# A change to a kernel

A Trainium2 kernel in raw Bass. Each change is traced through the code before it is run; then its result is given, and at the end why.

## The inputs

From the reference program:

~~~python
D_MODEL = 1024
BATCH = 1
SEQ = 256
DEPTH = 2
N_MIXERS = 2
N_SSM_LAYERS = (DEPTH + 1) // 2
N_ATTN_LAYERS = DEPTH // 2
SSM_WIDTH = D_MODEL
SSM_GROUP = 16
SSM_GROUPS = SSM_WIDTH // SSM_GROUP
SSM_STATE = 64
DT_MIN = 1e-3
DT_MAX = 1e-1
HEAD_DIM = 128
N_HEADS = D_MODEL // HEAD_DIM
ATTN_WIDTH = N_HEADS * HEAD_DIM
ROT_DIM = HEAD_DIM // 4
ROPE_THETA = 500000.0
MOBA_BLOCK = 256
MOBA_TOPK = 3
Q_CHUNK = 128
NORM_EPS = 1e-6
MLA_HEADS = 8
MLA_NOPE = 64
MLA_ROPE = 32
MLA_V = 64
MLA_Q_RANK = 256
MLA_KV_RANK = 128
Q_BLOCK = 128
CONV_CH = 512
CONV_WIDTH = 31
RET_HEADS = 4
RET_DK = 128
RET_DV = 256
RET_CHUNK = 128
FFN_HIDDEN = -(-8 * D_MODEL // (3 * 256)) * 256
N_BRANCH = 3
ROPE_BASE = 10000.0
EPS = 1e-6
IN_SPLITS = (MLA_Q_RANK, MLA_KV_RANK, MLA_ROPE, 2 * CONV_CH,
             RET_HEADS * RET_DK, RET_HEADS * RET_DK, RET_HEADS * RET_DV, RET_HEADS * RET_DV,
             N_BRANCH * D_MODEL)
_drawn_inputs = setup_inputs
def setup_inputs(seed=0):
    out = dict(first_inputs(seed))
    for name, value in second_inputs(seed + 1).items():
        if name != "x":
            out[name + "_2"] = value
    return out
def setup_inputs(seed=0):
    import zlib
    import numpy as np
    out = dict(_drawn_inputs(seed))
    spreads = {}
    factors = {'norm_g': 3.538,
     'ssm_a_re': 43.493,
     'ssm_b_glu': 8.0,
     'attn_q_gain': 8.0,
     'attn_k_gain': 8.0,
     'ln_ffn_post_2': 16.783,
     'mla_q_norm_2': 21.819,
     'mla_kv_norm_2': 8.0,
     'conv_ln_g_2': 22.512,
     'conv_ln_b_2': 23.856,
     'ret_gn_g_2': 27.552,
     'ln_mix_post_2': 8.0,
     'ln_ffn_pre_2': 3.658,
     'conv_b_dw_2': 8.0,
     'ret_decay_logits_2': 29.72}
    for name, (base, spread) in spreads.items():
        noise = np.random.default_rng([zlib.crc32(name.encode()), seed]).standard_normal(out[name].shape)
        drawn = base * np.exp(spread * noise) if base else spread * noise
        out[name] = __import__('jax').numpy.asarray(drawn.astype(out[name].dtype))
    for name, factor in factors.items():
        out[name] = (out[name] * factor).astype(out[name].dtype)
    return out
~~~

## The kernel

This version passes the check below. Parts that the changes do not touch are left out, as marked.

~~~python
import math
from contextlib import ExitStack
import numpy as np
import concourse.bass as bass
from concourse import mybir
F32 = mybir.dt.float32
F32R = mybir.dt.float32r
I32 = mybir.dt.int32
ALU = mybir.AluOpType
ACT = mybir.ActivationFunctionType
AX = mybir.AxisListType.X
P = 128
SEQ = 256
TT = SEQ // P
# ... lines 15 to 20 left out
Q = GROUPS // 2
PARTS = 4
PQ = Q // PARTS
PCOLS = D // PARTS
# ... lines 25 to 28 left out
DEPTH2 = 2
MLA_H, NOPE, ROPE, MV = 8, 64, 32, 64
MQK = NOPE + ROPE
QR, KVR = 256, 128
# ... lines 33 to 43 left out
WHOLE = 16
# ... lines 45 to 48 left out
def weight_plan():
    chunks = []
    def add(name, n, width, ktiles):
        slots = [(k, min(2, ktiles - k)) for k in range(0, ktiles, 2)]
        for i in range(n):
            chunks.append((f"{name}{i}", width, slots))
    add("ssm_in.", 4, 512, DT)
    add("glu.", 2, 512, DT)
    add("ssm_out.", 2, 512, DT)
    for i in ATTN_ORDER:
        chunks.append((f"attn_in.{i}", 512, [(k, 2) for k in range(0, DT, 2)]))
    add("attn_out.", 2, 512, DT)
# ... lines 61 to 70 stand in the diff
        add(f"L{l}.ret_o.", 2, 512, DT)
        add(f"L{l}.conv_o.", 2, 512, 4)
        add(f"L{l}.out.", 2, 512, DT)
        add(f"L{l}.ffn.", HID // FCH, 2 * FCH, DT)
        add(f"L{l}.down.", 2, 512, HT)
    slot, off, table, slots = 0, 0, {}, []
    for c, (name, width, parts) in enumerate(chunks):
        table[name] = dict(index=c, width=width, first=slot, n=len(parts))
        for k, nk in parts:
# ... lines 80 to 84 left out
    half = dim // 2
# ... lines 86 to 89 left out
CAUSAL = P + SEQ
# ... lines 91 to 99 left out
def shape_constants():
# ... lines 101 to 112 left out
    base = np.float32(10000.0)
# ... lines 114 to 128 left out
def build(nc, stream, consts, x_in, ssm_ab, ssm_ldt, ssm_bc, rows, qk_gain, positions, decay, conv_p, lat_gain, out):
    table, slots, _ = weight_plan()
    NS = len(slots)
# ... lines 132 to 139 left out
    tiled = ["glu.0", "glu.1", "ssm_out.1", "attn_out.0", "attn_out.1"] + [f"L{l}.{n}.1" for l in range(DEPTH2) for n in ("conv_o", "out", "down")]
# ... lines 141 to 143 left out
    ctx = ExitStack()
    with ctx:
        def sb(name, shape, dt=F32, scope=None):
            return (scope or ctx).enter_context(nc.sbuf_tensor(name, shape, dt))
# ... lines 148 to 154 stand in the diff
            bcq = sb("ssm_by_pair", [P, 4, Q, GROUP], F32, s0)
        with ExitStack() as s0:
            raw = sb("weights_raw", [P, R, SLOT], F32, s0)
        w_lo = sb("weights_lo", [P, R, SLOT], F32R)
        with ExitStack() as s0:
            c_alt = sb("c_mats_alt", [P, 4, PQ, SUB * GROUP], F32, s0)
# ... lines 161 to 167 stand in the diff
            p = n % R0 if n < WHOLE else min(range(R + R_MORE * more), key=lambda p: last_in.get(p, -1))
            place.append(p)
            if n >= WHOLE:
                last_in[p] = n
        loads = [place[:n + 1].count(place[n]) for n in range(NS)]
        before = [max((m for m in range(n) if place[m] == place[n]), default=None) for n in range(NS)]
        for a in begins:
            for p in range(R, R + R_MORE):
                n = min(n for n in range(a + R, NS) if place[n] == p)
                before[n] = max(a, before[n] or 0)
        def high(n, cols):
            return w_hi[:, place[n], cols] if place[n] < R else hi_more[:, place[n] - R, cols]
        def whole(n, cols):
# ... lines 181 to 186 stand in the diff
        hT = sb("h_T", [P, TT, D])
        gains = sb("gains", [P, 2, D])
        junk = sb("junk", [P, D])
# ... lines 190 to 202 left out
        with ExitStack() as s1:
# ... lines 204 to 207 left out
            par = sb("ssm_par", [P, 20, Q], F32, s1)
# ... lines 209 to 256 left out
        with ExitStack() as s4:
# ... lines 258 to 262 left out
            c_hi, c_lo = mo_hi, mo_lo
# ... lines 264 to 271 left out
            gates = sb("gates_T", [P, 3, TT, D], F32, s4)
            with ExitStack() as s5:
                cT = sb("lat_T", [P, TT, QR + KVR + ROPE], F32, s5)
# ... lines 275 to 289 stand in the diff
                r_s = sb("r_scores_T", [P, 2, TT, SEQ], F32, s6)
            with ExitStack() as s6:
                sb("conv_rows_offset", [P, 56], F32, s6)
# ... lines 293 to 302 left out
        acc = [[ctx.enter_context(nc.psum_tensor(f"acc{p}{t}", [P, 512], F32)) for t in range(TT)] for p in range(2)]
        turned_bank = [ctx.enter_context(nc.psum_tensor(f"turned{i}", [P, 512], F32)) for i in range(2)]
        mixed_bank = [ctx.enter_context(nc.psum_tensor(f"mixed{i}", [P, 512], F32)) for i in range(2)]
        consts_in, ssm_in = sem("consts_in"), sem("ssm_in")
# ... lines 307 to 322 left out
        hi_made = sem("weights_hi_made")
        lo_made = sem("weights_lo_made")
# ... lines 325 to 399 left out
        mla_copied = sem("mla_copied")
# ... lines 401 to 453 left out
        def split_name(name):
            layer = int(name[1]) if name[0] == "L" else 0
            kind = name.split(".", 1)[1] if name[0] == "L" else name
            base = kind.rstrip("0123456789")
            return layer, base, int(kind[len(base):])
        def reader_of(name, t):
            l, kind, i = split_name(name)
            n = 2 * i + t + 1
            return {
                "ssm_in.": (u_copied, n) if i < 2 else (z_silu, n - 4),
                "glu.": ((glu_biased, 2 * t + i + 1) if name[0] != "L" else
                         (conv_a_copied, 2 * l + t + 1) if i == 0 else (conv_tanh_made, 2 * l + t + 1)),
# ... lines 466 to 473 stand in the diff
                "mla_o.": (mla_weighed, 4 * l + n), "conv_o.": (conv_weighed, 4 * l + n),
                "ret_o.": (ret_weighed, 4 * l + n),
                "out.": (mix_scaled, 4 * l + n), "down.": (ffn_scaled, 4 * l + n),
                "ffn.": (ffn0_hid, TT * l + t + 1) if i == 0 else (ffn_gated if t == 0 else ffn_hid, FFN_F * l + i),
            }[kind]
# ... lines 479 to 518 left out
        def _(pe):
            pos = 0
            acc_user = [None, None]
            mix_user = [None, None]
            def whole_slot(s, par, first, last, tiles=range(TT)):
                pe.wait_ge(raw_in[place[pos]], landed(pos))
                w = s["width"]
                for t in tiles:
                    if first and acc_user[par]:
                        who, value = reader_of(acc_user[par], t)
                        pe.wait_ge(who, value)
                    for kk in range(s["nk"]):
                        k = s["k"] + kk
                        i = pe.matmul(acc[par][t][:, 0:w], f0[:, k, t * P:(t + 1) * P], whole(pos, slice(kk * w, (kk + 1) * w)),
                                      start=first and kk == 0, stop=last and kk == s["nk"] - 1)
                return i
            def wait_turned(n):
                if n > DT // 2:
                    pe.wait_ge(turned_lo, n - DT // 2)
# ... lines 538 to 547 stand in the diff
                    return h2_hi, h2_lo, 0
                if ".conv_o." in chunk:
                    return cf_hi, cf_lo, 0
# ... lines 551 to 564 stand in the diff
                        o = acc[par][m // 2][:, (m % 2) * SEQ:(m % 2 + 1) * SEQ]
# ... lines 566 to 571 stand in the diff
                c = table[s["chunk"]]
                par, w = c["par"], s["width"]
                hi, lo, k0 = f_tiles(s["chunk"])
                first, last = at == c["start"], at == c["end"] - 1
                if t == 0:
                    pe.wait_ge(lo_made, at + 1 - WHOLE)
                if first and acc_user[par]:
                    who, value = reader_of(acc_user[par], t)
                    pe.wait_ge(who, value)
                for kk in range(s["nk"]):
                    k = k0 + s["k"] + kk
                    wh, wl = (f(at, slice(kk * w, (kk + 1) * w)) for f in (high, low))
                    xh, xl = (f[:, k, t * P:(t + 1) * P] for f in (hi, lo))
# ... lines 585 to 589 left out
            def run(n):
                nonlocal pos
                for _ in range(n):
                    s = slots[pos]
                    c = table[s["chunk"]]
                    par = c["par"]
                    first, last = pos == c["start"], pos == c["end"] - 1
                    if pos < WHOLE:
# ... lines 598 to 605 stand in the diff
                    i.then_inc(slot_used, 1)
                    acc_user[par] = s["chunk"]
                    pos += 1
# ... lines 609 to 644 left out
            def turn(name, ktiles, src, ready, feeds=False, behind=1, begin=0):
# ... lines 646 to 653 left out
                for k in range(begin, ktiles, 2):
# ... lines 655 to 658 left out
                    for t in range(TT):
                        who, value = ready(t, k)
                        pe.wait_ge(who, value)
# ... lines 662 to 833 left out
            def heads(tag, n_heads, dk, src_q, src_k, qk, probs, probs_t, base, masked, roped, gap, product, ahead=()):
                for i in range(n_heads + 1):
# ... lines 836 to 852 left out
                    if i < n_heads:
                        pe.wait_ge(qk_copied, done + 1)
                        b = mix(f"{tag}.s{i}", *((scores_masked, done + 1) if masked else (probs_made, 2 * done + 2)))
                        for qt in range(TT):
                            cols = (slice(0, P), slice(P, CAUSAL))[qt] if masked else slice(qt * SEQ, (qt + 1) * SEQ)
# ... lines 858 to 868 left out
            def attn_gap():
                if slots[pos]["chunk"].startswith("attn_out."):
                    pe.wait_ge(attn_lo, slots[pos]["k"] // 2 + 1)
# ... lines 872 to 883 left out
            for l in range(DEPTH2):
# ... lines 885 to 895 left out
                def turned_rope():
                    pe.wait_ge(mla_roped, 2 * TT * (l + 1))
                    b = mix(f"L{l}.mla.qr", qk_copied, HEADS + 2 * l + 1)
                    for n in range(2):
                        for t in range(TT):
                            x = pe.transpose(b[:, n * SEQ + t * P:n * SEQ + (t + 1) * P],
                                             mq[:, t, 4 * n:4 * n + 4, :].rearrange("p h d -> p (h d)"), ident)
                    x.then_inc(mixed, 1)
                    b = mix(f"L{l}.mla.kr", qk_copied, HEADS + 2 * l + 2)
                    for t in range(TT):
# ... lines 906 to 912 stand in the diff
                    for qt in range(TT):
                        for e in range(2):
                            rows_ = slice(NOPE * e, NOPE * (e + 1))
                            pe.matmul(b[e][:, qt * SEQ:(qt + 1) * SEQ], qn[rows_, pair, qt * P:(qt + 1) * P], kn[rows_, pair, :],
# ... lines 917 to 924 left out
                def turned_probs(pair):
                    pe.wait_ge(probs_scaled, 2 * (HEADS + MLA_H * l + 2 * pair + 2))
                    wait_turned(len(turn_at))
                    for e in range(2):
                        probs_at[f"L{l}.{2 * pair + e}"] = pos
                        for qt in range(TT):
                            for kt in range(TT):
                                n = 2 * kt + qt
# ... lines 933 to 939 stand in the diff
                    wait_turned(n - 1)
                    for kt in range(TT):
                        for e in range(2):
                            x = pe.matmul(turned_bank[n % 2][MV * e:MV * (e + 1), 0:SEQ], mv[:, kt, 2 * pair + e, :],
# ... lines 944 to 1053 left out
        def _(sp):
# ... lines 1055 to 1068 left out
            def y_to_rows(qd):
# ... lines 1070 to 1072 left out
                cols = slice(qd * PCOLS, (qd + 1) * PCOLS)
# ... lines 1074 to 1079 left out
            for s, d in enumerate(slots):
                n = d["nk"] * d["width"]
                if s < DT // 2:
                    cols = slice(s * 2 * P, (s + 1) * 2 * P)
                    sp.dma_start(xT[:, :, cols], x_in[:, :, cols]).then_inc(x_in4[s], 16)
# ... lines 1085 to 1099 left out
                sp.dma_start(whole(s, slice(0, n)), src).then_inc(*loaded(s))
            for t in range(TT):
                for h, e in enumerate(halves):
                    sp.wait_ge(x_normed, 8 * DEPTH2 - 3 + 2 * t + h)
# ... lines 1104 to 1106 left out
        def _(act):
            pos = 0
            def make_hi(s):
                n = slots[s]["nk"] * slots[s]["width"]
                if s < WHOLE:
                    return
# ... lines 1113 to 1119 stand in the diff
                splits(p + AHEAD)
                act.wait_ge(mixed, n + 1)
                return mixed_bank[n % 2]
# ... lines 1123 to 1128 left out
            def turn_hi(name, dst, ktiles, scale=1.0, k0=0, begin=0, ahead=AHEAD):
                for k in range(begin, ktiles, 2):
# ... lines 1131 to 1133 left out
                    nk = min(2, ktiles - k)
                    act.activation(dst[:, k0 + k:k0 + k + nk, :], turned_bank[n % 2][:, 0:nk * SEQ].rearrange("p (k t) -> p k t", t=SEQ),
                                   ACT.Copy, scale=scale).then_inc(turned_hi, 1)
# ... lines 1137 to 1145 left out
            def norm_square(name, t, half, ready, value):
                act.wait_ge(ready, value)
# ... lines 1148 to 1150 left out
            def tile_hi(name, t, half, scale=1.0, ahead=AHEAD):
# ... lines 1152 to 1154 left out
                act.activation(f_hi[:, 4 * half:4 * half + 4, t * P:(t + 1) * P],
                               turned_bank[n % 2][:, :].rearrange("p (k t) -> p k t", t=P),
                               ACT.Copy, scale=scale).then_inc(turned_hi, 1)
            def evac(name, tiles=range(TT)):
                l, kind, i = split_name(name)
                cols = slice(i * 512, (i + 1) * 512)
                odd = slice((i % 2) * 512, (i % 2 + 1) * 512)
                who = [reader_of(name, t) for t in range(TT)]
                if kind in ("ssm_out.", "attn_out.", "mla_o.", "conv_o.", "ret_o.") or (kind == "ret." and i < 2):
                    return
                for t in tiles:
                    b = bank_of(act, name, t)
                    read, value = who[t][0], who[t][1]
                    if kind == "ssm_in." and i < 2:
                        act.wait_ge(norm_roots, 1)
                        act.activation(uT[:, t, cols], b, ACT.Copy, scale=stats_of("hn", 6)[:, 2 + t:3 + t]).then_inc(read, 1)
                        act.wait_ge(read, value)
                        act.dma_start(u_scr[2 * JB * i:2 * JB * (i + 1), t * P:(t + 1) * P, :].rearrange("j p d -> p j d"),
                                      uT[:, t, cols].rearrange("p (j d) -> p j d", d=GB * GROUP)).then_inc(u_stored[i], 16)
# ... lines 1174 to 1176 left out
                    elif kind == "attn_in." and i < 4:
# ... lines 1178 to 1180 left out
                        act.activation(sq[:, t, :], b, ACT.Square).then_inc(read, 1)
                    elif kind == "attn_in." and i < 6:
                        act.activation(vT[:, t, odd], b, ACT.Copy).then_inc(read, 1)
                    elif kind == "attn_in.":
                        act.activation(z_heads(i, t), b, ACT.Tanh, scale=0.5).then_inc(attn_z_tanh, 1)
                    elif kind == "lat.":
                        a = stats_of(f"L{l}.lat", 8)
                        act.activation(cT[:, t, :], b, ACT.Copy).then_inc(read, 1)
                        act.wait_ge(read, value)
                        squares(cT[:, t, 0:QR], a[:, t:t + 1], lat_sums, 4 * l + 2 * t + 1)
                        squares(cT[:, t, QR:QR + KVR], a[:, 2 + t:3 + t], lat_sums, 4 * l + 2 * t + 2)
                    elif kind == "glu." and i == 0:
# ... lines 1193 to 1203 stand in the diff
                    elif kind == "ret.":
                        act.activation(ret_g[:, t, odd], b, ACT.Tanh, scale=0.5).then_inc(ret_g_tanh, 1)
                    elif kind == "gate.":
                        act.activation(gates[:, i // 2, t, odd], b, ACT.Tanh, scale=0.5).then_inc(read, 1)
# ... lines 1208 to 1223 left out
            act.dma_start(ab[:, :, :], ssm_ab).then_inc(ssm_in, 16)
# ... lines 1225 to 1244 left out
            act.activation(par[:, 2, :], par[:, 0, :], ACT.Exp).then_inc(ssm_mag, 1)
            act.activation(par[:, 13, :], par[:, 0, :], ACT.Exp, scale=float(SUB)).then_inc(ssm_mag, 1)
            act.wait_ge(angles, 1)
            act.activation(par[:, 3:5, :].rearrange("p a q -> p (a q)"), ang_w[:, 2 * Q:4 * Q], ACT.Sin).then_inc(sines, 1)
# ... lines 1249 to 1259 left out
            act.activation(minus_pi[:, :, :], pw[:, 1, 1:SUB + 1, :], ACT.Copy, scale=-1.0).then_inc(minus_powers_made, 1)
# ... lines 1261 to 1276 left out
            def turned_b(qd, n):
# ... lines 1278 to 1280 left out
                act.activation(b_mat_T[:, n // 2, 4 * (n % 2):4 * (n % 2) + 4, :], b[:, :].rearrange("p (q c) -> p q c", c=P),
                               ACT.Copy).then_inc(b_T_copied, 1)
# ... lines 1283 to 1482 left out
            for l in range(DEPTH2):
# ... lines 1484 to 1564 left out
                for h in range(RH):
                    b = take(f"L{l}.ro{h}")
                    o = (rqT, rkT)[h // 2][:, :, (h % 2) * RDV:(h % 2 + 1) * RDV]
                    act.activation(o, b[:, :].rearrange("p (t e) -> p t e", t=TT), ACT.Copy).then_inc(ret_o_copied, 1)
# ... lines 1569 to 1586 left out
                act.activation(cf_hi[:, :, :].rearrange("p k t -> p (k t)"), flat, ACT.Copy, scale=0.5).then_inc(conv_hi, 1)
# ... lines 1588 to 1593 left out
                for c in range(HT // 2 + 1):
                    if c < HT // 2:
                        run(4)
                    if c == 1:
                        act.activation(h2_hi[:, 0:2, :].rearrange("p k t -> p (k t)"), take(f"L{l}.f0")[:, :],
                                       ACT.Copy, scale=0.5).then_inc(hid_hi, 1)
                    elif c > 1:
                        act.wait_ge(ffn_hid, FFN_F * l + c - 1)
                        act.activation(h2_hi[:, 2 * c - 2:2 * c, :].rearrange("p k t -> p (k t)"), ffn_h[:, (c - 1) % 2, :],
                                       ACT.Copy, scale=0.5).then_inc(hid_hi, 1)
# ... lines 1604 to 1609 left out
        def _(dve):
            count = Count()
            pos = 0
            def make_lo(s):
                n = slots[s]["nk"] * slots[s]["width"]
# ... lines 1615 to 1622 stand in the diff
                splits(p + AHEAD)
                dve.wait_ge(mixed, n + 1)
                return mixed_bank[n % 2]
# ... lines 1626 to 1631 left out
            def turn_lo(name, hi, lo, ktiles, scale=1.0, k0=0, begin=0, ahead=AHEAD):
                for k in range(begin, ktiles, 2):
# ... lines 1634 to 1636 left out
                    nk = min(2, ktiles - k)
                    dve.scalar_tensor_tensor(out=lo[:, k0 + k:k0 + k + nk, :].rearrange("p k t -> p (k t)"),
                                             in0=turned_bank[n % 2][:, 0:nk * SEQ], scalar=scale,
                                             in1=hi[:, k0 + k:k0 + k + nk, :].rearrange("p k t -> p (k t)").bitcast(F32),
                                             op0=ALU.mult, op1=ALU.subtract).then_inc(turned_lo, 1)
# ... lines 1642 to 1647 left out
            def cmul(o_r, o_i, a_r, a_i, b_r, b_i, w):
# ... lines 1649 to 1653 left out
                tt(o_r, w[0], w[1], ALU.subtract).then_inc(dve_steps, count())
# ... lines 1655 to 1662 left out
            def tile_lo(name, t, half, scale=1.0, ahead=AHEAD):
# ... lines 1664 to 1667 left out
                stt(f_lo[part], turned_bank[n % 2][:, :].rearrange("p (k t) -> p k t", t=P), scale,
                    f_hi[part].bitcast(F32), ALU.mult, ALU.subtract).then_inc(turned_lo, 1)
            def evac(name, tiles=range(TT)):
                l, kind, i = split_name(name)
                cols = slice(i * 512, (i + 1) * 512)
                odd = slice((i % 2) * 512, (i % 2 + 1) * 512)
                who = [reader_of(name, t) for t in range(TT)]
                if kind == "attn_in." and i < 4:
                    qk_sums(i)
                    if i % 2 == 0:
                        splits(table[name]["end"] + AHEAD + 1)
                        qk_norm(i)
                        splits(table[name]["end"] + AHEAD + 2)
                        qk_rope(i)
                    return
# ... lines 1683 to 1692 stand in the diff
                for t in tiles:
                    b = bank_of(dve, name, t)
                    read = who[t][0]
                    if kind == "ssm_in.":
                        dve.wait_ge(z_tanh, 2 * (i - 2) + t + 1)
                        stt(zT[:, t, odd], zT[:, t, odd], 1.0, b, ALU.add).then_inc(read, 1)
                    elif kind in ("ssm_out.", "attn_out."):
                        tt(xT[:, t, cols], b, xT[:, t, cols], ALU.add).then_inc(read, 1)
                    elif kind == "attn_in.":
                        dve.wait_ge(attn_z_tanh, 2 * (i - 6) + t + 1)
                        stt(z_heads(i, t), z_heads(i, t), 1.0, b, ALU.add).then_inc(read, 1)
# ... lines 1704 to 1708 left out
                    elif kind == "ret.":
                        dve.wait_ge(ret_g_tanh, 4 * l + 2 * (i - 4) + t + 1)
                        stt(ret_g[:, t, odd], ret_g[:, t, odd], 1.0, b, ALU.add).then_inc(read, 1)
                    elif kind == "mla_o.":
                        stt(gates[:, 0, t, cols], gates[:, 0, t, cols], 1.0, b, ALU.add).then_inc(read, 1)
                    elif kind in ("conv_o.", "ret_o."):
                        n = 1 if kind == "conv_o." else 2
                        stt(gates[:, n, t, cols], gates[:, n, t, cols], 1.0, b, ALU.add).then_inc(read, 1)
                        dve.wait_ge(read, who[t][1])
# ... lines 1718 to 1722 left out
                    elif kind in ("out.", "down."):
                        dve.wait_ge(post_sums, 8 * l + (kind == "down.") * 4 + 2 * i + t + 1)
                        g = gain_row(dve, f"L{l}.mix_post" if kind == "out." else f"L{l}.ffn_post")
                        tt(hT[:, t, cols], b, g[:, cols], ALU.mult).then_inc(read, 1)
                    elif kind == "ffn." and i == 0:
# ... lines 1728 to 1731 left out
                        tt(ffn_h[:, 0, part], ffn_t[:, 0, part], b[:, FCH:2 * FCH], ALU.mult).then_inc(read, 1)
                    elif kind == "ffn." and t == 0:
                        dve.wait_ge(ffn_tanh, FFN_F * l + i)
                        stt(ffn_t[:, i % 2, :], ffn_t[:, i % 2, :], 1.0, b, ALU.add).then_inc(read, 1)
                    elif kind == "ffn.":
                        dve.wait_ge(ffn_gated, FFN_F * l + i)
                        tt(ffn_h[:, i % 2, :], ffn_t[:, i % 2, :], b, ALU.mult).then_inc(read, 1)
# ... lines 1739 to 1743 left out
            def reduced(ang, turns_w, both):
# ... lines 1745 to 1748 left out
                ts(turns_w, turns_w, ROUND, ROUND, ALU.add, ALU.subtract).then_inc(dve_steps, count())
# ... lines 1750 to 1976 left out
            def y_gated(part):
# ... lines 1978 to 1980 left out
                cols = slice(part * PCOLS, (part + 1) * PCOLS)
# ... lines 1982 to 2041 left out
            def post_normed_tail(name, l, kind, gain):
                nonlocal pos
                last = f"L{l}.{kind}1"
# ... lines 2045 to 2100 left out
            def heads(tag, n_heads, stt_, base, masked, gap, extra, out):
                for i in range(n_heads + 1):
                    gap(i, 0)
                    if i < n_heads:
# ... lines 2105 to 2107 left out
                        if masked:
                            src = a_s[:, i % 2, :]
                            stt(src, b[:, 0:CAUSAL], HD ** -0.5, const[:, C_MASK:C_COS1], ALU.mult, ALU.add).then_inc(scores_masked, 1)
                            dve.wait_ge(scores_masked, base + i + 1)
                            dve.tensor_reduce(m[:, 0:1], src[:, 0:P], AX, ALU.max, negate=True)
                            dve.tensor_reduce(m[:, 1:2], src[:, P:CAUSAL], AX, ALU.max, negate=True).then_inc(max_found, 1)
                        else:
                            dve.tensor_reduce(m[:, 0:2], sc, AX, ALU.max, negate=True).then_inc(dve_steps, count())
                            dve.wait_ge(dve_steps, count.n)
                            ts(m[:, 6:8], m[:, 0:2], MQK ** -0.5, None, ALU.mult).then_inc(max_found, 1)
                    extra(i, 0)
                    if i < n_heads:
                        dve.wait_ge(probs_made, 2 * (base + i + 1))
# ... lines 2121 to 2127 left out
            def attn_lo_of(a, n, made):
                dve.wait_ge(attn_hi, made)
                flat = [x[:, a:a + n, :].rearrange("p h q -> p (h q)") for x in (ao_lo, gF, ao_hi)]
                stt(flat[0], flat[1], 0.5, flat[2].bitcast(F32), ALU.mult, ALU.subtract).then_inc(attn_lo, 1)
# ... lines 2132 to 2182 left out
            def latent(l):
                a = stats_of(f"L{l}.lat", 8)
                dve.wait_ge(lat_roots, l + 1)
                dve.wait_ge(layer_params_in, 48 * (l + 1))
                for t in range(TT):
# ... lines 2188 to 2194 stand in the diff
                    c, s = (mla_rot[:, k, t, :].unsqueeze(1).broadcast_to([P, MLA_H, half]) for k in range(2))
                    x1, x2 = mq[:, t, :, 0:half], mq[:, t, :, half:ROPE]
                    w = [rope_w[:, k, :, :] for k in range(4)]
# ... lines 2198 to 2204 left out
                    tt(x1, w[0], w[1], ALU.subtract).then_inc(dve_steps, count())
                    tt(x2, w[2], w[3], ALU.add).then_inc(mla_roped, 1)
                for t in range(TT):
# ... lines 2208 to 2217 left out
                    tt(mk[:, t, :, 0:half], every[0], every[1], ALU.subtract).then_inc(dve_steps, count())
                    tt(mk[:, t, :, half:ROPE], every[2], every[3], ALU.add).then_inc(mla_roped, 1)
            def ret_rope(l, i, t, b, read):
# ... lines 2221 to 2231 left out
                tt(w[3], v[:, :, 0:half], s, ALU.mult).then_inc(read, 1)
                dve.wait_ge(read, 4 * l + 2 * i + t + 1)
                tt(o[:, :, 0:half], w[0], w[1], ALU.subtract).then_inc(dve_steps, count())
# ... lines 2235 to 2379 left out
        def _(pool):
# ... lines 2381 to 2409 left out
            def squared_turn(o, x, done=None):
# ... lines 2411 to 2415 left out
                last = pool.tensor_scalar(o[:, 1, :], par[:, 14, :], 2.0, None, ALU.mult)
# ... lines 2417 to 2463 left out
            for l in range(DEPTH2):
# ... lines 2465 to 2467 left out
                pool.dma_start(latp[:, 0:QR], lat_gain[l, 0:QR].partition_broadcast(P)).then_inc(layer_params_in, 16)
                pool.dma_start(latp[:, QR:QR + KVR], lat_gain[l, QR:QR + KVR].partition_broadcast(P)).then_inc(layer_params_in, 16)
# ... lines 2470 to 2473 left out
                pool.tensor_scalar(a[:, 4:6], a[:, 0:2], 1.0 / QR, EPS, ALU.mult, ALU.add).then_inc(pool_steps, count())
                pool.tensor_scalar(a[:, 6:8], a[:, 2:4], 1.0 / KVR, EPS, ALU.mult, ALU.add).then_inc(pool_steps, count())
# ... lines 2476 to 2509 left out
def lay_out(inputs):
    a = {k: np.asarray(v) for k, v in inputs.items()}
    table, slots, total = weight_plan()
    def weights(name):
        l, kind = (int(name[1]), name.split(".", 1)[1]) if name[0] == "L" else (0, name)
        base = kind.rstrip("0123456789")
# ... lines 2516 to 2525 left out
        if base == "glu.":
            return w_in[:, lat:lat + conv][:, c]
        if base == "ret.":
# ... lines 2529 to 2548 stand in the diff
        if s["chunk"] != last:
            last = s["chunk"]
            block = weights(last)
        rows = block[s["k"] * P:(s["k"] + s["nk"]) * P]
# ... lines 2553 to 2591 left out
~~~

## The check

Each version is built for the chip and then run in the instruction-level simulator with its race detector on. The run must end, and the outputs must be finite and agree with the reference within bounds. A version can fail by a data race, a semaphore race, a deadlock, NaN or inf, wrong values, a read of memory that it has not written, or a refusal by the build. The simulator fills memory that was never written with NaN and refuses most reads of bytes that still belong to an earlier tile.

## Change 1, to the kernel above

~~~diff
--- before.py
+++ after.py
@@ -61,10 +61,8 @@
     for l in range(DEPTH2):
         add(f"L{l}.lat.", 1, QR + KVR + ROPE, DT)
         add(f"L{l}.glu.", 2, 512, DT)
-        add(f"L{l}.uqn.", 1, MLA_H * NOPE, QR // P)
-        add(f"L{l}.uqr.", 1, MLA_H * ROPE, QR // P)
-        add(f"L{l}.ukn.", 1, MLA_H * NOPE, KVR // P)
-        add(f"L{l}.ukv.", 1, MLA_H * MV, KVR // P)
+        add(f"L{l}.uq.", 2, 384, QR // P)
+        add(f"L{l}.ukv.", 2, 512, KVR // P)
         add(f"L{l}.ret.", 6, 512, DT)
         add(f"L{l}.gate.", 6, 512, DT)
         add(f"L{l}.mla_o.", 2, 512, 4)
@@ -148,7 +146,7 @@
         def sem(name):
             return ctx.enter_context(nc.semaphore(name))
         with_channels = [name for name in table if ".ffn." in name or name in ("attn_in.6", "attn_in.7")
-                         or (name[0] == "L" and (".glu." in name or ".uqn." in name or ".ukn." in name))]
+                         or (name[0] == "L" and ".glu." in name)]
         sb("weights_offset", [P, 16])
         with ExitStack() as s0:
             sb("weights_near", [P, R0, SLOT], F32, s0)
@@ -161,7 +159,7 @@
             f0 = sb("hn_F", [P, DT, SEQ], F32, s0)
         w_hi = sb("weights_hi", [P, R, SLOT], F32R)
         begins = [table["attn_in.0"]["start"]] + [table[f"L{l}.lat.0"]["start"] + MLA_END for l in range(DEPTH2)]
-        ends = [table[f"L{l}.uqn.0"]["start"] for l in range(DEPTH2)] + [NS]
+        ends = [table[f"L{l}.uq.0"]["start"] for l in range(DEPTH2)] + [NS]
         place, last_in = [], {}
         for n in range(NS):
             more = any(a + R <= n < b for a, b in zip(begins, ends))
@@ -181,6 +179,22 @@
             return raw[:, place[n], cols] if place[n] < R else raw_more[:, place[n] - R, cols]
         def low(n, cols):
             return w_lo[:, place[n], cols] if place[n] < R else lo_more[:, place[n] - R, cols]
+        def uq_parts(n, nope, rope):
+            h = split_name(slots[n]["chunk"])[2]
+            x = whole(n, slice(0, QR // P * 4 * MQK)).rearrange("p (k h d) -> p k h d", k=QR // P, h=4)
+            parts = [(nope.rearrange("p (k h d) -> p k h d", k=QR // P, h=4), x[:, :, :, 0:NOPE])]
+            for k in range(QR // P):
+                o = rope[:, k, 4 * ROPE * h:4 * ROPE * (h + 1)].rearrange("p (e b d) -> p b e d", e=2, b=2)
+                parts.append((o, x[:, k, :, NOPE:].rearrange("p (b e) d -> p b e d", b=2)))
+            return parts
+        def uq_high(n):
+            return uq_parts(n, high(n, slice(0, QR // P * 4 * NOPE)), uqr_hi)
+        def uq_low(n):
+            return uq_parts(n, uq_lo[:, split_name(slots[n]["chunk"])[2], :, :].rearrange("p k c -> p (k c)"), uqr_lo)
+        def by_head(x):
+            return x.rearrange("p (h a d) -> p h a d", h=4, a=2)
+        def by_part(x):
+            return x.rearrange("p (a h d) -> p h a d", a=2, h=4)
         const = sb("consts", [P, N_CONST])
         ident = const[:, C_ID:C_ID + P]
         xT = sb("x_T", [P, TT, D])
@@ -275,15 +289,21 @@
                 cnT = sb("lat_norm_T", [P, TT, QR + KVR], F32, s5)
             r_d = sb("r_decay_T", [P, RH, TT, SEQ], F32, s4)
             with ExitStack() as s5:
+                with ExitStack() as s7:
+                    uq_lo = sb("uq_lo", [P, 2, QR // P, 4 * NOPE], F32R, s7)
+                    ukv_lo = sb("ukv_lo", [P, 2, 4 * (NOPE + MV)], F32R, s7)
+                    uqr_hi = sb("uq_rope_hi", [P, QR // P, MLA_H * ROPE], F32R, s7)
+                    uqr_lo = sb("uq_rope_lo", [P, QR // P, MLA_H * ROPE], F32R, s7)
+                m_p = sb("m_probs", [P, 2, TT, SEQ], F32, s5)
+                m_pt = sb("m_probs_T", [P, 2, TT, TT, P], F32, s5)
+                sb("latent_lows", [P, 1024], F32, s5)
                 qn = sb("mla_q_nope_F", [P, MLA_H // 2, SEQ], F32, s5)
-                kn = sb("mla_k_nope_F", [P, MLA_H // 2, SEQ], F32, s5)
                 mq = sb("mla_q_rope_T", [P, TT, MLA_H, ROPE], F32, s5)
                 mk = sb("mla_k_rope_T", [P, TT, 4, ROPE], F32, s5)
                 qr = sb("mla_q_rope_F", [P, 2, SEQ], F32, s5)
                 kr = sb("mla_k_rope_F", [P, SEQ], F32, s5)
+                kn = sb("mla_k_nope_F", [P, MLA_H // 2, SEQ], F32, s5)
                 mv = sb("mla_v_T", [P, TT, MLA_H, MV], F32, s5)
-                m_p = sb("m_probs", [P, 2, TT, SEQ], F32, s5)
-                m_pt = sb("m_probs_T", [P, 2, TT, TT, P], F32, s5)
                 m_st = sb("m_stat", [P, 2, 8], F32, s5)
             with ExitStack() as s6:
                 r_qk = sb("r_qk_F", [P, RH, 512], F32, s6)
@@ -466,8 +486,7 @@
                 "ssm_out.": (x_updated, n), "attn_out.": (x_updated, 4 + 2 * t + i + 1),
                 "attn_in.": (squares_made, 2 * QK_NO[i] + t + 1) if i < 4 else (v_copied, n - 8) if i < 6 else (attn_z_silu, n - 12),
                 "lat.": (lat_copied, 2 * l + t + 1),
-                "uqn.": (mla_copied, 8 * l + n), "uqr.": (mla_copied, 8 * l + 2 + n),
-                "ukn.": (mla_copied, 8 * l + 4 + n), "ukv.": (mla_copied, 8 * l + 6 + n),
+                "uq.": (mla_copied, 7 * l + (n - 1 if i else 1)), "ukv.": (mla_copied, 7 * l + 3 + n),
                 "ret.": ((ret_rope_read, 4 * l + n) if i < 2 else (ret_v_copied, 4 * l + n - 4) if i < 4
                          else (ret_g_silu, 4 * l + n - 8)),
                 "gate.": (gate_tanh, 12 * l + n),
@@ -538,10 +557,6 @@
                 else:
                     pe.wait_ge(turned_hi, n)
             def f_tiles(chunk):
-                if ".uqn." in chunk or ".uqr." in chunk:
-                    return c_hi, c_lo, 0
-                if ".ukn." in chunk or ".ukv." in chunk:
-                    return c_hi, c_lo, QR // P
                 if ".mla_o." in chunk:
                     return mo_hi, mo_lo, 0
                 if ".down." in chunk:
@@ -551,14 +566,14 @@
                 if chunk.startswith("attn_out."):
                     return ao_hi, ao_lo, 0
                 return f_hi, f_lo, 0
-            def hidden_slot(s, par, hi, lo, k0, first, last):
+            def hidden_slot(s, par, hi, lo, first, last):
                 if first and acc_user[par]:
                     for t in range(TT):
                         who, value = reader_of(acc_user[par], t)
                         pe.wait_ge(who, value)
                 w = s["width"]
                 for kk in range(s["nk"]):
-                    k = k0 + s["k"] + kk
+                    k = s["k"] + kk
                     for m in range(w // P):
                         cols = slice(kk * w + m * P, kk * w + (m + 1) * P)
                         wh, wl = high(pos, cols), low(pos, cols)
@@ -566,6 +581,37 @@
                         pe.matmul(o, wh, hi[:, k, :], start=first and kk == 0 and m % 2 == 0, stop=False, skip_group_check=True)
                         pe.matmul(o, wl, hi[:, k, :], start=False, stop=False, skip_group_check=True)
                         i = pe.matmul(o, wh, lo[:, k, :], start=False, stop=last and kk == s["nk"] - 1, skip_group_check=True)
+                return i
+            def latent_slot(s, par):
+                _, kind, half = split_name(s["chunk"])
+                q = kind == "uq."
+                k0 = 0 if q else QR // P
+                pe.wait_ge(lo_made, pos + 1 - WHOLE)
+                for t in range(TT):
+                    who, value = reader_of(acc_user[par], t)
+                    pe.wait_ge(who, value)
+                for kk in range(s["nk"]):
+                    for m in range(2):
+                        cols = slice(m * P, (m + 1) * P)
+                        wh = high(pos, slice(kk * SEQ + m * P, kk * SEQ + (m + 1) * P))
+                        wl = uq_lo[:, half, kk, cols] if q else ukv_lo[:, half, cols]
+                        o = acc[par][0][:, m * SEQ:(m + 1) * SEQ]
+                        pe.matmul(o, wh, c_hi[:, k0 + kk, :], start=kk == 0 and m == 0, stop=False, skip_group_check=True)
+                        pe.matmul(o, wl, c_hi[:, k0 + kk, :], start=False, stop=False, skip_group_check=True)
+                        i = pe.matmul(o, wh, c_lo[:, k0 + kk, :], start=False, stop=kk == s["nk"] - 1, skip_group_check=True)
+                if q and not half:
+                    return i
+                for t in range(TT):
+                    for kk in range(s["nk"]):
+                        xh, xl = (f[:, k0 + kk, t * P:(t + 1) * P] for f in (c_hi, c_lo))
+                        if q:
+                            wh, wl = uqr_hi[:, kk, :], uqr_lo[:, kk, :]
+                        else:
+                            wh, wl = high(pos, slice(4 * NOPE, 4 * (NOPE + MV))), ukv_lo[:, half, 4 * NOPE:]
+                        o = acc[par][1][:, t * SEQ:(t + 1) * SEQ]
+                        pe.matmul(o, xh, wh, start=t == 0 and kk == 0, stop=False, skip_group_check=True)
+                        pe.matmul(o, xh, wl, start=False, stop=False, skip_group_check=True)
+                        i = pe.matmul(o, xl, wh, start=False, stop=kk == s["nk"] - 1, skip_group_check=True)
                 return i
             def tile_slot(at, t):
                 s = slots[at]
@@ -598,8 +644,10 @@
                         i = whole_slot(s, par, first, last)
                     elif s["chunk"] in with_channels:
                         pe.wait_ge(lo_made, pos + 1 - WHOLE)
-                        hi, lo, k0 = f_tiles(s["chunk"])
-                        i = hidden_slot(s, par, hi, lo, k0, first, last)
+                        hi, lo, _ = f_tiles(s["chunk"])
+                        i = hidden_slot(s, par, hi, lo, first, last)
+                    elif ".uq." in s["chunk"] or ".ukv." in s["chunk"]:
+                        i = latent_slot(s, par)
                     else:
                         for t in range(TT):
                             i = tile_slot(pos, t)
@@ -906,7 +954,7 @@
                         x = pe.transpose(b[:, t * P:(t + 1) * P], mk[:, t, :, :].rearrange("p h d -> p (h d)"), ident)
                     x.then_inc(mixed, 1)
                 def mla_scores(pair):
-                    pe.wait_ge(mla_copied, 8 * l + 6)
+                    pe.wait_ge(mla_copied, 7 * l + 6)
                     pe.wait_ge(qk_copied, HEADS + 2 * (l + 1))
                     heads_of = [2 * pair + e for e in range(2)]
                     b = [mix(f"L{l}.mla.s{h}", probs_made, 2 * (HEADS + MLA_H * l + h + 1)) for h in heads_of]
@@ -933,7 +981,7 @@
                                 x = pe.transpose(turned_bank[e][:, n * P:(n + 1) * P], m_p[:, e, qt, kt * P:(kt + 1) * P], ident)
                         x.then_inc(mla_probs_turned, 1)
                 def mla_product(pair):
-                    pe.wait_ge(mla_copied, 8 * (l + 1))
+                    pe.wait_ge(mla_copied, 7 * (l + 1))
                     pe.wait_ge(probs_T_copied, HEADS + MLA_H * l + 2 * pair + 2)
                     n = len(turn_at)
                     turn_at[f"L{l}.mla.pair{pair}"] = (n, pos)
@@ -1113,7 +1161,14 @@
                 act.wait_ge(raw_in[place[s]], landed(s))
                 if s < WHOLE + R:
                     act.wait_ge(slot_used, WHOLE)
-                act.activation(high(s, slice(0, n)), whole(s, slice(0, n)), ACT.Copy).then_inc(hi_made, 1)
+                if ".uq." in slots[s]["chunk"]:
+                    for o, x in uq_high(s):
+                        i = act.activation(o, x, ACT.Copy)
+                    i.then_inc(hi_made, 1)
+                elif ".ukv." in slots[s]["chunk"]:
+                    act.activation(by_part(high(s, slice(0, n))), by_head(whole(s, slice(0, n))), ACT.Copy).then_inc(hi_made, 1)
+                else:
+                    act.activation(high(s, slice(0, n)), whole(s, slice(0, n)), ACT.Copy).then_inc(hi_made, 1)
             splits = splitter(make_hi)
             def take(name):
                 n, p = mix_at[name]
@@ -1193,11 +1248,15 @@
                         act.activation(conv_part(t), b.rearrange("p (k t) -> p k t", t=SEQ), ACT.Copy, scale=0.5).then_inc(read, 1)
                     elif kind == "glu.":
                         act.activation(conv_t[:, t, :], b, ACT.Tanh, scale=0.5).then_inc(read, 1)
-                    elif kind in ("uqn.", "ukn."):
-                        act.activation((qn if kind == "uqn." else kn)[:, 2 * t:2 * t + 2, :].rearrange("p h q -> p (h q)"), b,
+                    elif kind in ("uq.", "ukv.") and t == 0:
+                        act.activation((qn if kind == "uq." else kn)[:, 2 * i:2 * i + 2, :].rearrange("p h q -> p (h q)"),
+                                       acc[table[name]["par"]][0][:, :], ACT.Copy).then_inc(read, 1)
+                    elif kind == "uq." and i == 1:
+                        act.activation(mq[:, :, :, :].rearrange("p t h d -> p (t h d)"), acc[table[name]["par"]][1][:, :],
                                        ACT.Copy).then_inc(read, 1)
-                    elif kind in ("uqr.", "ukv."):
-                        act.activation((mq if kind == "uqr." else mv)[:, t, :, :].rearrange("p h d -> p (h d)"), b,
+                    elif kind == "ukv.":
+                        act.activation(mv[:, :, 4 * i:4 * i + 4, :],
+                                       acc[table[name]["par"]][1][:, :].rearrange("p (t h d) -> p t h d", t=TT, h=4),
                                        ACT.Copy).then_inc(read, 1)
                     elif kind == "ret." and i < 4:
                         act.activation(rv[:, t, odd], b, ACT.Copy).then_inc(read, 1)
@@ -1615,8 +1674,17 @@
                 if s < WHOLE:
                     return
                 dve.wait_ge(hi_made, s + 1 - WHOLE)
-                dve.tensor_tensor(low(s, slice(0, n)), whole(s, slice(0, n)), high(s, slice(0, n)).bitcast(F32),
-                                  ALU.subtract).then_inc(lo_made, 1)
+                if ".uq." in slots[s]["chunk"]:
+                    for (o, x), (h, _) in zip(uq_low(s), uq_high(s)):
+                        i = dve.tensor_tensor(o, x, h.bitcast(F32), ALU.subtract)
+                    i.then_inc(lo_made, 1)
+                elif ".ukv." in slots[s]["chunk"]:
+                    o = ukv_lo[:, split_name(slots[s]["chunk"])[2], :]
+                    dve.tensor_tensor(by_part(o), by_head(whole(s, slice(0, n))), by_part(high(s, slice(0, n))).bitcast(F32),
+                                      ALU.subtract).then_inc(lo_made, 1)
+                else:
+                    dve.tensor_tensor(low(s, slice(0, n)), whole(s, slice(0, n)), high(s, slice(0, n)).bitcast(F32),
+                                      ALU.subtract).then_inc(lo_made, 1)
             splits = splitter(make_lo)
             def take(name):
                 n, p = mix_at[name]
@@ -1683,10 +1751,10 @@
                 if kind == "lat.":
                     latent(l)
                     return
-                if kind == "uqr.":
+                if kind == "uq." and i == 1:
                     mla_rope(l)
                     return
-                if (kind in ("uqn.", "ukn.", "ukv.", "gate.") or (kind == "ssm_in." and i < 2)
+                if (kind in ("uq.", "ukv.", "gate.") or (kind == "ssm_in." and i < 2)
                         or (kind == "attn_in." and i < 6) or (kind == "ret." and 2 <= i < 4)
                         or (kind == "glu." and name[0] == "L" and i == 0)):
                     return
@@ -2188,7 +2256,7 @@
                     stt(cnT[:, t, 0:QR], cT[:, t, 0:QR], a[:, 4 + t:5 + t], latp[:, 0:QR]).then_inc(dve_steps, count())
                     stt(cnT[:, t, QR:QR + KVR], cT[:, t, QR:QR + KVR], a[:, 6 + t:7 + t], latp[:, QR:QR + KVR]).then_inc(lat_rows, 1)
             def mla_rope(l):
-                dve.wait_ge(mla_copied, 8 * l + 4)
+                dve.wait_ge(mla_copied, 7 * l + 3)
                 half = ROPE // 2
                 dve.wait_ge(conv_in, 2 * (l + 1))
                 for t in range(TT):
@@ -2529,20 +2597,12 @@
             return w_in[:, lat + conv:lat + conv + ret][:, c]
         if base == "gate.":
             return w_in[:, lat + conv + ret:][:, c]
-        uq, ukv = a["mla_w_uq_2"][l].reshape(QR, MLA_H, MQK), a["mla_w_ukv_2"][l].reshape(KVR, MLA_H, NOPE + MV)
-        if base == "uqn.":
-            return uq[:, :, 0:NOPE].reshape(QR, -1)
-        if base == "uqr.":
-            order = [4 * n + 2 * (j % 2) + j // 2 for n in range(2) for j in range(4)]
-            return uq[:, order, NOPE:].reshape(QR, -1)
-        if base == "ukn.":
-            return ukv[:, :, 0:NOPE].reshape(KVR, -1)
-        if base == "ukv.":
-            return ukv[:, :, NOPE:].reshape(KVR, -1)
+        if base == "uq.":
+            return a["mla_w_uq_2"][l][:, 384 * i:384 * (i + 1)]
         if base == "ffn.":
             f = slice(FCH * i, FCH * (i + 1))
             return np.concatenate([a["ffn_w_gate_2"][l][:, f], a["ffn_w_up_2"][l][:, f]], axis=1)
-        return a[{"mla_o.": "mla_w_o_2", "conv_o.": "conv_w_pw_2", "ret_o.": "ret_w_o_2",
+        return a[{"ukv.": "mla_w_ukv_2", "mla_o.": "mla_w_o_2", "conv_o.": "conv_w_pw_2", "ret_o.": "ret_w_o_2",
                   "out.": "w_out_2", "down.": "ffn_w_down_2"}[base]][l][:, c]
     parts, block, last = [], None, None
     for s in slots:
~~~

### Trace

1. The hunks, in order.
- `weight_plan`: `uqn/uqr/ukn/ukv` (one chunk each) become `uq.0/1` (width 384) and `ukv.0/1` (width 512).
- `with_channels` loses the latent names, and `ends` uses `uq.0`.
- Views `uq_parts`, `uq_high`, `uq_low`, `by_head`, `by_part` are added.
- SBUF: `uq_lo`, `ukv_lo`, `uqr_hi`, `uqr_lo` sit in scope s7, under `m_p`, `m_pt` and `latent_lows`. `kn` moves behind `kr`.
- `reader_of`: `mla_copied` counts 7 per layer.
- `f_tiles` and `hidden_slot` lose the latent cases, and `latent_slot` is added with its dispatch in `run`.
- Waits in `mla_scores`, `mla_product` and `mla_rope` are renumbered.
- `make_hi`, `make_lo` and ACT `evac` get latent branches. DVE `evac` gets new names.
- `lay_out` passes slices of the raw weights.

2. Slots. Before: `uqn` and `uqr` had QR // P = 2 k-tiles, so one slot each, and `ukn` and `ukv` had one k-tile, so one slot each: 4 slots. After: `uq` gives 2 and `ukv` gives 2, again 4 slots in 4 chunks. Does `MLA_END`, an offset from `lat.0`, go stale? No: the slot count is unchanged, and so is any alternation of `par` by chunk. Stream columns before: 1024 + 512 + 512 + 512 = 2560. After: 768 + 768 + 512 + 512 = 2560.

3. Weight views. `uq_parts` takes 2 * 4 * 96 = 768 columns as k, h, d. The nope part goes to k*256 + h*64 + d, 512 columns. `latent_slot` reads `kk * SEQ + m * P`, that is 0, 128, 256, 384, which is the same layout. Column block m of half i holds heads 4i+2m and 4i+2m+1. The evacuation puts it in `qn[:, 2i+m]`, and `mla_scores` reads pair p with rows 64e, so head 2p+e agrees.

4. Rope order. The old table placed at position 4n+j the head 4n + 2(j%2) + j//2. The new target `(e b d) -> b e d` has j = 2e+b and the source `(b e)` is head 2b+e, so j%2 = b and j//2 = e give the same head. For h = 0 the columns are 0:128, for h = 1 128:256. The lows use the identical list, and `zip(uq_low(s), uq_high(s))` pairs each with its high. x is the same raw view in both.

5. The ukv views. Raw is head, (nope, v), 64. `by_part` writes a*256 + h*64 + d, so nope is at 0:256 and v at 256:512. `latent_slot` reads m*128 for nope and `4 * NOPE` onward for v. `ukv_lo` has the same layout. `mv[:, :, 4i:4i+4, :]` takes acc columns t*256 + h*64 + d, matching `o = acc[par][1][:, t * SEQ:...]`. The views have at most three free dimensions. `lay_out` gives `ukv` the slice `c`, defined in left-out lines; it must be the 512-wide slice the neighbouring two-chunk weights already use.

6. PSUM flags. In `acc[par][0]` the first matmul (kk 0, m 0) starts and clears the bank's bits. The m = 1 region starts with bits clear and overwrites, and its later products add. For kk = 1 nothing starts. The Trainium skill's page "PSUM — Partial Sum Buffer" allows exactly this: `first_mm` once per bank, disjoint columns. `acc[par][1]` does likewise with t = 0, kk = 0. For `uq.0` the second bank is untouched, and no branch in the printed `evac` reads it: t = 1, i = 0 fails every latent condition. Moving widths are 256, and the output fits 512 columns.

7. Semaphore counts. Per layer ACT increments `mla_copied`: uq.0 once (1), uq.1 t0, t1 (2, 3), ukv.0 (4, 5), ukv.1 (6, 7). `reader_of` gives 1, 1, then n-1 = 2, 3, then 3+n = 4, 5, 6, 7. Layer 1 adds 7. `mla_rope` waits 7l+3, after `mq` is whole. `mla_scores` waits 7l+6, after the last `kn`. `mla_product` waits 7l+7, after `mv`. Could a later chunk overwrite an unread bank? `latent_slot` waits on both tiles' readers of `acc_user[par]` before its first matmul. All increments come from ACT, so no mixed incrementers arise.

8. Making the splits. `make_hi` increments once, on the last of three activations; `make_lo` waits `hi_made` and increments once on its last instruction. The "PSUM" page states that ScalarE and VectorE queues are strict FIFO, so the last completion covers the earlier writes. Rope in `uq.1` needs half 0 too: DVE made that for the preceding slot, and PE waits `lo_made` for pos + 1 - WHOLE. Each low subtraction reads raw and a high that ACT finished before `hi_made`. `uqr_hi` outside the rotating ring is rewritten only by the next layer's slots, after all of this layer's later slots.

9. Overlay. s7 bytes: `uq_lo` 2*2*256*4 = 4096, `ukv_lo` 4096, `uqr_hi` 2048, `uqr_lo` 2048, total 12288. Over it: `m_p` 4096, `m_pt` 4096, `latent_lows` 4096, total 12288. `qn` therefore begins past the lows, and evacuating `uq.0` cannot overwrite lows still needed by `ukv.1`. `m_p` is first written from scores that PE issues after all four latent slots. The "TensorE" page says matmuls complete in program order, so the `mixed` wait covers the low reads.

10. Are lows written ahead of PE, while extra ring slots of `glu` still live in `hi_more`/`raw_more` memory? `ends` stops those slots before `uq.0`, but `make_lo` runs ahead. Where the `*_more` tensors lie is left out. The printed part gives a constraint: they are in use during retention (from lat + `MLA_END`), so they cannot overlap live `r_qk` (4*512*4 = 8192) and `r_s` (4096). Those total 12288 from the same base, exactly the extent of the lows. So the lows lie in memory that the extra ring must avoid.

11. `m_p` and `m_pt` now lie under `r_qk`, where `qn` and `kn` were. Is `m_pt`, read by the last product, overwritten by retention copies? Those copies take banks from PE transposes; whether any is issued before the last `mla_product` is in left-out lines. Conv rows begin 224 bytes above the same base, and the lines ahead of their first write are also left out. No printed line shows a conflict. This stays the largest open risk.

12. Space. The s5 scope was 26 KiB + 64 bytes and is now 30 KiB + 64 bytes. The total cannot be formed, because the neighbouring scopes are left out. Growth of 4 KiB in an overlaid scope need not raise the peak.

13. Other names. `split_name` is defined below `uq_parts` but is called only when the engine programs are traced, after its definition. `hidden_slot` is called with the reduced argument list in its only printed call. DVE `evac` returns for `uq.0` and `ukv.*`, and runs `mla_rope` at `uq.1`, the same second position as `uqr.0`.

14. Weighing. Layouts, counts, flags and parity all close. The riskiest new access is the early write of `uq_lo` and `uqr_hi`. It closes by the 12288-byte match with `r_qk` plus `r_s` and by `latent_lows` keeping `qn` away. The remaining doubt is a race with an unseen tenant of that memory, conv rows or early retention copies. The forecast is a pass.

Verdict before the run: it passes the check (chance of passing: 73 in 100).

### Result

The version passed the check. It also gave the right result on a Trainium2 chip.

## Why change 1 passed

A near version failed with a data race:

~~~text
RaceCondition: Single-core race (core 0)
READ(weights_raw) without proper synchronization with prior op WRITE(weights_lo) which is DVE instruction #465, but this READ is only synchronized with DVE instructions through #456.
Prior Instruction I-11569 : DVE TensorTensor wait:S[weights_hi_made]>=69 out=[dt.float32r@weights_lo_set+2048:[[6144, 128], [1, 512]]] in=[dt.float32@weights_raw_set+2048:[[6144, 128], [96, 8], [1, 64]], dt.float32@weights_hi_set+2048:[[6144, 128], [1, 512]]] op=AluOpType.subtract 
[cut]
~~~

From that version to this one (the hunks that bear on the fault; 3 others are left out):

~~~diff
--- before.py
+++ after.py
@@ -180,11 +180,16 @@
         def low(n, cols):
             return w_lo[:, place[n], cols] if place[n] < R else lo_more[:, place[n] - R, cols]
-        def uq_parts(n, half, rope):
+        def uq_parts(n, nope, rope):
             h = split_name(slots[n]["chunk"])[2]
-            x = whole(n, slice(0, 2 * 4 * MQK)).rearrange("p (k h d) -> p k h d", k=2, h=4)
-            yield half(n, slice(0, 2 * 4 * NOPE)).rearrange("p (k h d) -> p k h d", k=2, h=4), x[:, :, :, 0:NOPE]
-            for k in range(2):
+            x = whole(n, slice(0, QR // P * 4 * MQK)).rearrange("p (k h d) -> p k h d", k=QR // P, h=4)
+            parts = [(nope.rearrange("p (k h d) -> p k h d", k=QR // P, h=4), x[:, :, :, 0:NOPE])]
+            for k in range(QR // P):
                 o = rope[:, k, 4 * ROPE * h:4 * ROPE * (h + 1)].rearrange("p (e b d) -> p b e d", e=2, b=2)
-                yield o, x[:, k, :, NOPE:].rearrange("p (b e) d -> p b e d", b=2)
+                parts.append((o, x[:, k, :, NOPE:].rearrange("p (b e) d -> p b e d", b=2)))
+            return parts
+        def uq_high(n):
+            return uq_parts(n, high(n, slice(0, QR // P * 4 * NOPE)), uqr_hi)
+        def uq_low(n):
+            return uq_parts(n, uq_lo[:, split_name(slots[n]["chunk"])[2], :, :].rearrange("p k c -> p (k c)"), uqr_lo)
         def by_head(x):
             return x.rearrange("p (h a d) -> p h a d", h=4, a=2)
@@ -285,6 +290,12 @@
             r_d = sb("r_decay_T", [P, RH, TT, SEQ], F32, s4)
             with ExitStack() as s5:
-                uqr_hi = sb("uq_rope_hi", [P, QR // P, MLA_H * ROPE], F32R, s5)
-                uqr_lo = sb("uq_rope_lo", [P, QR // P, MLA_H * ROPE], F32R, s5)
+                with ExitStack() as s7:
+                    uq_lo = sb("uq_lo", [P, 2, QR // P, 4 * NOPE], F32R, s7)
+                    ukv_lo = sb("ukv_lo", [P, 2, 4 * (NOPE + MV)], F32R, s7)
+                    uqr_hi = sb("uq_rope_hi", [P, QR // P, MLA_H * ROPE], F32R, s7)
+                    uqr_lo = sb("uq_rope_lo", [P, QR // P, MLA_H * ROPE], F32R, s7)
+                m_p = sb("m_probs", [P, 2, TT, SEQ], F32, s5)
+                m_pt = sb("m_probs_T", [P, 2, TT, TT, P], F32, s5)
+                sb("latent_lows", [P, 1024], F32, s5)
                 qn = sb("mla_q_nope_F", [P, MLA_H // 2, SEQ], F32, s5)
                 mq = sb("mla_q_rope_T", [P, TT, MLA_H, ROPE], F32, s5)
@@ -582,22 +592,21 @@
                     pe.wait_ge(who, value)
                 for kk in range(s["nk"]):
-                    k = kk if q else QR // P
                     for m in range(2):
-                        cols = slice(kk * SEQ + m * P, kk * SEQ + (m + 1) * P)
-                        wh, wl = high(pos, cols), low(pos, cols)
+                        cols = slice(m * P, (m + 1) * P)
+                        wh = high(pos, slice(kk * SEQ + m * P, kk * SEQ + (m + 1) * P))
+                        wl = uq_lo[:, half, kk, cols] if q else ukv_lo[:, half, cols]
                         o = acc[par][0][:, m * SEQ:(m + 1) * SEQ]
-                        pe.matmul(o, wh, c_hi[:, k, :], start=kk == 0 and m == 0, stop=False, skip_group_check=True)
-                        pe.matmul(o, wl, c_hi[:, k, :], start=False, stop=False, skip_group_check=True)
-                        i = pe.matmul(o, wh, c_lo[:, k, :], start=False, stop=kk == s["nk"] - 1, skip_group_check=True)
+                        pe.matmul(o, wh, c_hi[:, k0 + kk, :], start=kk == 0 and m == 0, stop=False, skip_group_check=True)
+                        pe.matmul(o, wl, c_hi[:, k0 + kk, :], start=False, stop=False, skip_group_check=True)
+                        i = pe.matmul(o, wh, c_lo[:, k0 + kk, :], start=False, stop=kk == s["nk"] - 1, skip_group_check=True)
                 if q and not half:
                     return i
                 for t in range(TT):
                     for kk in range(s["nk"]):
-                        k = kk if q else QR // P
-                        xh, xl = (f[:, k, t * P:(t + 1) * P] for f in (c_hi, c_lo))
+                        xh, xl = (f[:, k0 + kk, t * P:(t + 1) * P] for f in (c_hi, c_lo))
                         if q:
                             wh, wl = uqr_hi[:, kk, :], uqr_lo[:, kk, :]
                         else:
-                            wh, wl = high(pos, slice(4 * NOPE, 4 * (NOPE + MV))), low(pos, slice(4 * NOPE, 4 * (NOPE + MV)))
+                            wh, wl = high(pos, slice(4 * NOPE, 4 * (NOPE + MV))), ukv_lo[:, half, 4 * NOPE:]
                         o = acc[par][1][:, t * SEQ:(t + 1) * SEQ]
                         pe.matmul(o, xh, wh, start=t == 0 and kk == 0, stop=False, skip_group_check=True)
@@ -1667,10 +1676,11 @@
                 dve.wait_ge(hi_made, s + 1 - WHOLE)
                 if ".uq." in slots[s]["chunk"]:
-                    for (o, x), (h, _) in zip(uq_parts(s, low, uqr_lo), uq_parts(s, high, uqr_hi)):
+                    for (o, x), (h, _) in zip(uq_low(s), uq_high(s)):
                         i = dve.tensor_tensor(o, x, h.bitcast(F32), ALU.subtract)
                     i.then_inc(lo_made, 1)
                 elif ".ukv." in slots[s]["chunk"]:
-                    dve.tensor_tensor(by_part(low(s, slice(0, n))), by_head(whole(s, slice(0, n))),
-                                      by_part(high(s, slice(0, n))).bitcast(F32), ALU.subtract).then_inc(lo_made, 1)
+                    o = ukv_lo[:, split_name(slots[s]["chunk"])[2], :]
+                    dve.tensor_tensor(by_part(o), by_head(whole(s, slice(0, n))), by_part(high(s, slice(0, n))).bitcast(F32),
+                                      ALU.subtract).then_inc(lo_made, 1)
                 else:
                     dve.tensor_tensor(low(s, slice(0, n)), whole(s, slice(0, n)), high(s, slice(0, n)).bitcast(F32),
~~~

The easiest place to break is `make_lo`. `weights_raw` is allocated in a scope that closes just before `w_lo = sb("weights_lo", [P, R, SLOT], F32R)`, with the same shape, so both names share bytes. The normal split is safe because its `low` and `whole` patterns are identical, each element replacing itself.

For `uq` the patterns differ. The near version's message shows raw read as `[[96, 8], [1, 64]]` and lows written as `[1, 512]` at the same offset and pitch. The compact output covers columns 0 to 511 of the 768 raw columns, including rope columns such as 64 to 95. The rope subtractions issued next on DVE still read those. The racing reader is likely one of them: it was ordered only through #456, not #465. A wait alone would leave overwritten weights (not run). `ukv`, permuted by `by_part`, had the same in-place hazard.

Here `uq_low` targets `uq_lo` and `uqr_lo`, and `ukv` targets `ukv_lo`, so raw stays intact until the slot is reloaded. PE reads the lows under those names, and `latent_lows` keeps `qn` beyond them.

The rule, from the code's allocation and the message: an output overlaying its input must not overwrite an element of it that is still to be read, or it must go elsewhere.

The trace in hindsight. The forecast was right, but its deciding reason was partial: step 9's 12288-byte overlay, recounted, is sound, yet no step noticed that `weights_raw` and `weights_lo` share bytes. Step 8 checked "Each low subtraction reads raw and a high" without asking what the write destroys. Steps 5, 10 and 11 rest on left-out lines: the slice `c`, the place of the extra ring, and the conv and retention order. The pass settles these for the checker, and the correct chip result fits.

To carry over. When a split changes its element layout, check the allocation scopes for an output buffer laid over its own input, and compare the write pattern with every read of that input still to come.
